# A change to a kernel

A Trainium2 kernel in raw Bass for eight cores. Each change is traced through the code before it is run; then its result is given, and at the end why.

## The reference

~~~python
import jax, jax.numpy as jnp
from jax import lax
import numpy as np
D_MODEL = 1024
BATCH = 4
SEQ = 4096
DEPTH = 1
CHUNK = 64
HEAD_DIM = 64
FOX_HEADS = 8
FOX_WIDTH = FOX_HEADS * HEAD_DIM
SGU_GROUPS = 8
SGU_GROUP_DIM = 64
SGU_WIDTH = SGU_GROUPS * SGU_GROUP_DIM
SGU_LEN = 128
Q_BLOCK = 128
N_BRANCH = 2
D_FF = 4 * D_MODEL
IN_COLS = 3 * FOX_WIDTH + FOX_HEADS + 2 * SGU_WIDTH + N_BRANCH * D_MODEL
EPS = 1e-6
kernel_name = "hybrid_fox_gmlp_gated_block"
def rmsnorm(x, g):
    xf = x.astype(jnp.float32)
    y = xf * lax.rsqrt(jnp.mean(xf * xf, axis=-1, keepdims=True) + EPS)
    return (y * g.astype(jnp.float32)).astype(x.dtype)
def layernorm(x, g, b):
    xf = x.astype(jnp.float32)
    mu = jnp.mean(xf, axis=-1, keepdims=True)
    xc = xf - mu
    y = xc * lax.rsqrt(jnp.mean(xc * xc, axis=-1, keepdims=True) + EPS)
    return (y * g.astype(jnp.float32) + b.astype(jnp.float32)).astype(x.dtype)
def forgetting_attention(q, k, v, logf):
    b, s, h, dh = q.shape
    c = jnp.cumsum(logf, axis=1)
    c_bh = jnp.transpose(c, (0, 2, 1))
    scale = dh ** -0.5
    outs = []
    for i in range(s // Q_BLOCK):
        s0 = i * Q_BLOCK
        e = s0 + Q_BLOCK
        logits = jnp.einsum('bqhd,bkhd->bhqk', q[:, s0:e], k[:, :e]).astype(jnp.float32) * scale
        logits = logits + c_bh[:, :, s0:e, None] - c_bh[:, :, None, :e]
        qpos = s0 + jnp.arange(Q_BLOCK)
        mask = qpos[:, None] >= jnp.arange(e)[None, :]
        logits = jnp.where(mask[None, None], logits, -jnp.inf)
        p = jax.nn.softmax(logits, axis=-1)
        outs.append(jnp.einsum('bhqk,bkhd->bqhd', p.astype(v.dtype), v[:, :e]))
    return jnp.concatenate(outs, axis=1)
def spatial_gating(u, v, ln_g, ln_b, w_s, b_s):
    b, s, _ = v.shape
    v = layernorm(v, ln_g, ln_b)
    vc = v.reshape(b, s // SGU_LEN, SGU_LEN, SGU_GROUPS, SGU_GROUP_DIM)
    chunk_id = jnp.arange(SGU_LEN) // CHUNK
    mask = chunk_id[None, :] <= chunk_id[:, None]
    w = jnp.where(mask[None], w_s, 0)
    mixed = jnp.einsum('gij,bnjgc->bnigc', w, vc) + jnp.transpose(b_s)[None, None, :, :, None]
    return u * mixed.reshape(b, s, SGU_WIDTH)
def setup_inputs(seed: int = 0) -> dict:
    key = jax.random.key(seed)
    ks = jax.random.split(key, 16)
    f32 = jnp.float32
    nrm = lambda k, shape, fan_in: jax.random.normal(k, shape, f32) * (fan_in ** -0.5)
    return {
        "x": jax.random.normal(ks[0], (BATCH, SEQ, D_MODEL), f32),
        "norm1_g": 1.0 + 0.02 * jax.random.normal(ks[1], (DEPTH, D_MODEL), f32),
        "w_in": nrm(ks[2], (DEPTH, D_MODEL, IN_COLS), D_MODEL),
        "b_f": jax.random.uniform(ks[3], (DEPTH, FOX_HEADS), f32, 1.0, 3.0),
        "ln_v_g": 1.0 + 0.02 * jax.random.normal(ks[4], (DEPTH, SGU_WIDTH), f32),
        "ln_v_b": 0.02 * jax.random.normal(ks[5], (DEPTH, SGU_WIDTH), f32),
        "w_sgu": nrm(ks[6], (DEPTH, SGU_GROUPS, SGU_LEN, SGU_LEN), SGU_LEN),
        "b_sgu": 1.0 + 0.1 * jax.random.normal(ks[7], (DEPTH, SGU_GROUPS, SGU_LEN), f32),
        "w_a": nrm(ks[8], (DEPTH, FOX_WIDTH, D_MODEL), FOX_WIDTH),
        "w_b": nrm(ks[9], (DEPTH, SGU_WIDTH, D_MODEL), SGU_WIDTH),
        "w_o": nrm(ks[10], (DEPTH, D_MODEL, D_MODEL), D_MODEL),
        "norm2_g": 1.0 + 0.02 * jax.random.normal(ks[11], (DEPTH, D_MODEL), f32),
        "w_up": nrm(ks[12], (DEPTH, D_MODEL, D_FF), D_MODEL),
        "w_down": nrm(ks[13], (DEPTH, D_FF, D_MODEL), D_FF),
        "normf_g": 1.0 + 0.02 * jax.random.normal(ks[14], (D_MODEL,), f32),
    }
def reference(x, norm1_g, w_in, b_f, ln_v_g, ln_v_b, w_sgu, b_sgu, w_a, w_b, w_o,
              norm2_g, w_up, w_down, normf_g):
    bsz, seq, _ = x.shape
    splits = np.cumsum([FOX_WIDTH, FOX_WIDTH, FOX_WIDTH, FOX_HEADS, SGU_WIDTH, SGU_WIDTH])
    for l in range(DEPTH):
        h = rmsnorm(x, norm1_g[l])
        p = h @ w_in[l]
        q, k, v, f_logit, u, sv, gates = jnp.split(p, splits, axis=-1)
        heads = (bsz, seq, FOX_HEADS, HEAD_DIM)
        logf = jax.nn.log_sigmoid((f_logit + b_f[l]).astype(jnp.float32))
        y_a = forgetting_attention(q.reshape(heads), k.reshape(heads), v.reshape(heads), logf)
        y_a = y_a.reshape(bsz, seq, FOX_WIDTH) @ w_a[l]
        y_b = spatial_gating(jax.nn.gelu(u), jax.nn.gelu(sv), ln_v_g[l], ln_v_b[l],
                             w_sgu[l], b_sgu[l]) @ w_b[l]
        g_a, g_b = jnp.split(gates, N_BRANCH, axis=-1)
        merged = jax.nn.sigmoid(g_a) * y_a + jax.nn.sigmoid(g_b) * y_b
        x = x + merged @ w_o[l]
        h2 = rmsnorm(x, norm2_g[l])
        x = x + jnp.square(jax.nn.relu(h2 @ w_up[l])) @ w_down[l]
    return rmsnorm(x, normf_g)
~~~

## The kernel

This version passes the check below. Parts that the changes do not touch are left out, as marked.

~~~python
import contextlib
from collections import deque
import numpy as np
import concourse.bass as bass
import concourse.mybir as mybir
from concourse.bass_utils import run_bass_kernel_spmd
F32 = mybir.dt.float32
BF16 = mybir.dt.bfloat16
AF = mybir.ActivationFunctionType
ALU = mybir.AluOpType
D = 1024
T = 2048
NH = 8
EPS = 1e-6
NEG = -240000.0
NAUG = 6
NIND = 16
KROWS = 64 + NAUG + NIND
class Buf:
    __slots__ = ("name", "w", "r", "rd", "cnt", "alias")
    def __init__(self, name):
        self.name = name
        self.w = None
        self.r = {}
        self.rd = []
        self.cnt = 0
        self.alias = []
class Op:
    __slots__ = ("eng", "fn", "deps", "sem", "val", "signal", "dma")
    def __init__(self, eng, fn, dma=False):
        self.eng = eng
        self.fn = fn
        self.deps = []
        self.sem = None
        self.val = None
        self.signal = False
        self.dma = dma
class Sched:
    ENGS = ("pe", "act", "dve", "pool", "sp")
    def __init__(self, nc):
        self.nc = nc
        self.ops = {e: [] for e in self.ENGS}
# ... lines 43 to 74 left out
    def op(self, eng, fn, reads=(), writes=()):
        return self._add(Op(eng, fn), reads, writes)
    def dma(self, eng, fn, reads=(), writes=(), sbuf=None):
        o = Op(eng, fn, dma=True)
        o.sem = sbuf
        sbuf.cnt += 1
        o.val = 16 * sbuf.cnt
        return self._add(o, reads, writes)
    def emit(self, stack):
        nc = self.nc
        eng_sem = {e: stack.enter_context(nc.semaphore("s_" + e)) for e in self.ENGS}
        bufsems = {}
        for e in self.ENGS:
            c = 0
            for o in self.ops[e]:
                if o.dma:
                    b = o.sem
                    if id(b) not in bufsems:
                        bufsems[id(b)] = stack.enter_context(nc.semaphore("d_" + b.name))
# ... lines 94 to 123 left out
KB = 1024
OFF_P = 0
OFF_T = 9 * KB
OFF_W = 19 * KB
OFF_HO = 43 * KB
OFF_VP = 75 * KB
OFF_QT = 107 * KB + 512
OFF_KP = 123 * KB + 512
OFF_QP = 139 * KB + 512
OFF_PT = 147 * KB + 512
OFF_X0 = 153 * KB + 512
OFF_X1 = 169 * KB + 512
OFF_SQ = 185 * KB + 512
OFF_HP = 193 * KB + 512
OFF_KS = 201 * KB + 512
OFF_AS = 205 * KB + 512
OFF_MG = OFF_KP
OFF_H2 = 155 * KB + 512
OFF_XR = 187 * KB + 512
ARENA = 207 * KB + 512
C_Q, C_K, C_V, C_F, C_U, C_SV, C_GA, C_GB = 0, 512, 1024, 1536, 1544, 2056, 2568, 3592
CST = 128 * 4
def build():
    nc = bass.Bass("TRN2", target_bir_lowering=False)
    dt_in = lambda n, s: nc.dram_tensor(n, s, F32, kind="ExternalInput").ap()
# ... lines 149 to 166 left out
    out_d = nc.dram_tensor("out", [4, 128, 8 * 512], F32, kind="ExternalOutput").ap()
    scrt_d = nc.dram_tensor("scrt", [4, 128, 4096], BF16, kind="Internal").ap()
    scrk_d = nc.dram_tensor("scrk", [NH * NAUG, 4096], BF16, kind="Internal").ap()
    scrq_d = nc.dram_tensor("scrq", [NH * NAUG, T], BF16, kind="Internal").ap()
    st = contextlib.ExitStack()
    with st:
        S = Sched(nc)
        arena = nc.alloc_sbuf_tensor("arena", [128, ARENA // 4], F32)
# ... lines 175 to 177 left out
        def reg(name, segs, parts=(0, 128)):
            assert name not in Bn, name
            b = Buf(name)
            for n2, (segs2, parts2) in ext.items():
                if parts[0] < parts2[1] and parts2[0] < parts[1]:
                    if any(o1 < o2 + l2 and o2 < o1 + l1 for o1, l1 in segs for o2, l2 in segs2):
                        b.alias.append(Bn[n2])
                        Bn[n2].alias.append(b)
            Bn[name] = b
            ext[name] = (segs, parts)
            return b
        def B(name):
            return Bn[name]
        def at(name, cols, dt, off, bufs=True, parts=(0, 128)):
            nb = cols * (4 if dt == F32 else 2)
            assert off + nb <= ARENA, name
            t = nc.alloc_sbuf_tensor_at(name, [128, cols], dt, offset=base + off)
            if bufs:
                reg(name, [(off, nb)], parts)
            return t
        pcur = [OFF_P]
        def palloc(name, cols, dt):
            nb = (cols * (4 if dt == F32 else 2) + 31) // 32 * 32
            t = at(name, cols, dt, pcur[0])
            pcur[0] += nb
            assert pcur[0] <= OFF_T
            return t
# ... lines 205 to 239 left out
        AK = at("AK", 8 * 48, BF16, sm + 1568)
        AQ = at("AQ", 4 * 48, BF16, sm + 2336)
        WV, WK, WQ = [at(n, 4096, BF16, OFF_W + 8 * KB * i) for i, n in enumerate(("WV", "WK", "WQ"))]
        hown = at("hown", 8 * T, BF16, OFF_HO, False)
        hprev = at("hprev", 8 * 512, BF16, OFF_HP, False)
        for kc in range(8):
# ... lines 246 to 248 left out
        VP = at("VP", 32 * 516, BF16, OFF_VP, False)
# ... lines 250 to 252 left out
        QT = at("QT", 4 * T, BF16, OFF_QT, False)
# ... lines 254 to 265 left out
        PT = [at("PT%d" % i, 1024, BF16, OFF_PT + 2 * KB * i) for i in range(3)]
# ... lines 267 to 271 left out
        for kc in range(8):
# ... lines 273 to 277 left out
        WU, WSV = [at(n, 4096, BF16, OFF_W + 8 * KB * i) for i, n in enumerate(("WU", "WSV"))]
# ... lines 279 to 284 left out
        for I in range(4):
# ... lines 286 to 293 left out
        for dc in range(8):
# ... lines 295 to 299 left out
        for dc in range(8):
# ... lines 301 to 303 left out
        for kc in range(8):
# ... lines 305 to 307 left out
        for kc in range(8):
# ... lines 309 to 319 left out
        pss = nc.alloc_psum_tensor("pss", [128, 8 * 512], F32)
        def ps(b, n=1):
            return pss[:, b * 512:(b + n) * 512]
        PB = []
# ... lines 324 to 328 left out
        def mm(out, lhsT, rhs, start, stop, r, w):
            S.op("pe", lambda e, a=(out, lhsT, rhs, start, stop): e.matmul(a[0], a[1], a[2], start=a[3], stop=a[4]), r, w)
        def act(out, in_, func, r, w, scale=1.0, bias=None):
            if bias is None:
                S.op("act", lambda e, a=(out, in_, func, scale): e.activation(out=a[0], in_=a[1], func=a[2], scale=a[3]), r, w)
            else:
                S.op("act", lambda e, a=(out, in_, func, scale, bias): e.activation(out=a[0], in_=a[1], func=a[2], scale=a[3], bias=a[4]), r, w)
        def acopy(out, in_, r, w):
            S.op("act", lambda e, a=(out, in_): e.copy(a[0], a[1]), r, w)
        def tt(eng, out, in0, in1, op, r, w):
            S.op(eng, lambda e, a=(out, in0, in1, op): e.tensor_tensor(a[0], a[1], a[2], a[3]), r, w)
        def ts(eng, out, in0, s1, s2, op0, op1, r, w):
            S.op(eng, lambda e, a=(out, in0, s1, s2, op0, op1): e.tensor_scalar(a[0], a[1], a[2], a[3], a[4], a[5]), r, w)
        def stt(out, in0, sc, in1, op0, op1, r, w):
            S.op("dve", lambda e, a=(out, in0, sc, in1, op0, op1): e.scalar_tensor_tensor(
                out=a[0], in0=a[1], scalar=a[2], in1=a[3], op0=a[4], op1=a[5]), r, w)
        def cp(eng, out, in_, r, w):
            S.op(eng, lambda e, a=(out, in_): e.tensor_copy(a[0], a[1]), r, w)
        def memset(eng, ap, v, w, r=()):
            S.op(eng, lambda e, a=(ap, v): e.memset(a[0], a[1]), r, w)
        def ld(eng, out, in_, wbuf, r=()):
            S.dma(eng, lambda e, a=(out, in_): e.dma_start(out=a[0], in_=a[1]), r, [wbuf], wbuf)
        order = []
        for I in range(4):
            order += [(1, I), (0, I)]
        def xload(pos, eng="pool"):
            own, I = order[pos]
            src = xown_d if own else xprev_d
            i_ = pos % 2
            for hf in range(4):
                bf = B("xb%d%d" % (i_, hf))
                S.dma(eng, lambda e, a=(xbuf[i_][:, hf * 1024:(hf + 1) * 1024], src[I, :, hf * 1024:(hf + 1) * 1024]): e.dma_start(out=a[0], in_=a[1]),
                      [], [bf], bf if eng == "pool" else Buf("xs%d" % hf))
        memset("dve", epsT[:], EPS, [B("epsT")])
        ld("act", gains[:], gains_d[:, :], B("gains"))
# ... lines 364 to 367 left out
        for i in range(4):
            ld("pool", WV[:, i * 1024:(i + 1) * 1024], wproj_d[0][:, i * 1024:(i + 1) * 1024], B("WV%d" % i), [B("xb03")] if i == 0 else [])
        xload(1)
        ld("pool", WK[:], wproj_d[1], B("WK"))
# ... lines 372 to 390 left out
        def hsl(pos, kc, c0, n):
            own, I = order[pos]
            if own:
                return hown[:, kc * T + I * 512 + c0:kc * T + I * 512 + c0 + n]
            return hprev[:, kc * 512 + c0:kc * 512 + c0 + n]
        def hbuf(pos, kc):
            own, I = order[pos]
            return B("ho%d_%d" % (kc, I)) if own else B("hp%d" % kc)
        ring = [6, 7, 0, 1, 2, 3, 4, 5]
        rk = [0]
        def fbank():
            b = ring[rk[0] % len(ring)]
            rk[0] += 1
            return b
        PASS = 0.2155
        late = deque()
        def later(n, fn):
            late.append([n, fn])
        def flush_late():
            while late:
                late.popleft()[1]()
        def sq_q(pos):
            i_ = pos % 2
            def mk(kc):
                return (0.0, lambda: act(sq[:, kc * 512:(kc + 1) * 512], xbuf[i_][:, kc * 512:(kc + 1) * 512], AF.Square,
                                         [B("xb%d%d" % (i_, kc // 2))], [B("sq%d" % kc)]))
            return [mk(kc) for kc in range(8)]
        rdone, fdone = set(), set()
        def rms_q(pos):
            i_ = pos % 2
            c = {}
            def q(j):
                if j == 0:
                    c["b"] = fbank()
                pb = c["b"]
                for kc in range(4 * j, 4 * j + 4):
                    mm(ps(pb), onesb[:], sq[:, kc * 512:(kc + 1) * 512], kc == 0, kc == 7, [B("sq%d" % kc), B("onesb")], [PB[pb]])
                if j == 1:
                    def fin():
                        act(rstd[i_][:], ps(pb), AF.Ln, [PB[pb], B("epsT")], [B("rstd%d" % i_)], scale=1.0 / 1024.0, bias=epsT[:, 0:1])
                        act(rstd[i_][:], rstd[i_][:], AF.Exp, [B("rstd%d" % i_)], [B("rstd%d" % i_)], scale=-0.5)
                        rdone.add(pos)
                    later(1, fin)
            return [(4 * PASS, lambda: q(0)), (4 * PASS, lambda: q(1))]
        def stt_q(pos):
            i_ = pos % 2
            def mk(kc):
                return (0.0, lambda: stt_1(pos, kc))
            return [mk(kc) for kc in range(8)]
        def stt_1(pos, kc):
            i_ = pos % 2
            while pos not in rdone:
                late.popleft()[1]()
            stt(hsl(pos, kc, 0, 512), xbuf[i_][:, kc * 512:(kc + 1) * 512], g1(kc), rstd[i_][:], ALU.mult, ALU.mult,
                                         [B("xb%d%d" % (i_, kc // 2)), B("rstd%d" % i_), B("gains")], [hbuf(pos, kc)])
        def unit_q(mms, evict):
            c = {}
            def q(j):
                if j == 0:
                    c["b"] = fbank()
                for kc in range(4 * j, 4 * j + 4):
                    mms(c["b"], kc)
                if j == 1:
                    evict(c["b"])
            return [(4 * PASS, lambda: q(0)), (4 * PASS, lambda: q(1))]
        def v_q(pos, blk):
            own, I = order[pos]
            gb = (4 * own + I) * 4 + blk
            def mms(pv, kc):
                mm(ps(pv), hsl(pos, kc, blk * 128, 128), WV[:, kc * 512:(kc + 1) * 512], kc == 0, kc == 7, [hbuf(pos, kc), B("WV%d" % (kc // 2))], [PB[pv]])
            def evict(pv):
                pv4 = ps(pv).rearrange("p (q e d) -> p q e d", e=2, d=64)
                cp("dve", VP4[:, gb, :, 0:64], pv4[:, :, 0, :], [PB[pv]], [B("VP%d" % gb)])
                cp("dve", VP4[:, gb, :, 65:129], pv4[:, :, 1, :], [PB[pv]], [B("VP%d" % gb)])
            return unit_q(mms, evict)
        def f_q(pos):
            own, I = order[pos]
            ci = 4 * own + I
            def q():
                pb = fbank()
                for blk in range(4):
                    for kc in range(8):
                        mm(pss[:, pb * 512 + blk * 8:pb * 512 + blk * 8 + 8], hsl(pos, kc, blk * 128, 128), wf[:, kc * 8:(kc + 1) * 8],
                           kc == 0, kc == 7, [hbuf(pos, kc), B("wf")], [PB[pb]])
                tt("dve", zt[:], pss[:, pb * 512:pb * 512 + 32], bfb[:], ALU.add, [PB[pb], B("bfb")], [B("zt")])
                def fin():
                    act(et[:], zt[:], AF.Exp, [B("zt")], [B("et")], scale=-1.0)
                    act(spt_all[:, ci * 32:(ci + 1) * 32], et[:], AF.Ln, [B("et")], [B("spt%d" % ci)], bias=1.0)
                    fdone.add(pos)
                later(2, fin)
            return [(0.85, q)]
        ksn = [0]
        def kq_q(pos, p, isq):
            own, I = order[pos]
            ci = 4 * own + I
            wt, wn = (WQ, "WQ") if isq else (WK, "WK")
            def mms(pb, kc):
                mm(ps(pb), wt[:, kc * 512 + p * 128:kc * 512 + (p + 1) * 128], hsl(pos, kc, 0, 512), kc == 0, kc == 7, [hbuf(pos, kc), B(wn)], [PB[pb]])
            def evict(pb):
                if isq:
                    cp("dve", QT[:, p * T + I * 512:p * T + (I + 1) * 512], ps(pb), [PB[pb]], [B("QT%d_%d" % (p, I))])
                else:
                    ki = ksn[0] % 4
                    ksn[0] += 1
                    cp("dve", kst[ki][:], ps(pb), [PB[pb]], [B("kst%d" % ki)])
                    S.dma("sp", lambda e, a=(scrt_d[p, :, ci * 512:(ci + 1) * 512], kst[ki][:]): e.dma_start(out=a[0], in_=a[1]),
                          [B("kst%d" % ki)], [B("scrt%d_%d" % (p, ci))], B("kst%d" % ki))
            return unit_q(mms, evict)
        SPA = [B("spt%d" % i) for i in range(8)]
        sp3 = spt_all[:, :].rearrange("p (b h) -> p b h", h=8)
# ... lines 501 to 503 left out
        def fin_tot(c):
            def q():
                while 2 * c not in fdone or 2 * c + 1 not in fdone:
                    late.popleft()[1]()
                pb = fbank()
                for h in range(8):
                    mm(pss[0:32, pb * 512 + h:pb * 512 + h + 1], sp3[:, :, h], onesf[:, 0:1], True, True, SPA + [B("onesf")], [PB[pb]])
                cp("dve", totT[0:32, :], pss[0:32, pb * 512:pb * 512 + 8], [PB[pb]], [B("totT")])
                t_b = totT[0:32, :].unsqueeze(1).broadcast_to([32, 4, 8])
                for o in range(2):
                    b0 = 16 * o + 4 * c
                    tt("dve", xfin[0:32, o * 32:(o + 1) * 32].rearrange("p (b h) -> p b h", h=8),
                       bexp[0:32, b0:b0 + 4].unsqueeze(2).broadcast_to([32, 4, 8]), t_b, ALU.mult, [B("bexp"), B("totT")], [B("xfin")])
            return [(0.5, q)]
        def fin_cum(c):
            def q():
                pb = fbank()
                o = pss[:, pb * 512:pb * 512 + 64]
                mm(o, trif[:], spo[:, :, c * 32:(c + 1) * 32], True, False, [B("trif"), B("spt%d" % c), B("spt%d" % (4 + c))], [PB[pb]])
                mm(o, onesf[0:32, :], xfin[0:32, :], False, True, [B("onesf"), B("xfin")], [PB[pb]])
                cp("dve", hia[:], o, [PB[pb]], [B("hia")])
                tt("dve", r1a[:], o, hia[:], ALU.subtract, [PB[pb], B("hia")], [B("r1a")])
                cp("dve", loa[:], r1a[:], [B("r1a")], [B("loa")])
                tt("dve", r2a[:], r1a[:], loa[:], ALU.subtract, [B("r1a"), B("loa")], [B("r2a")])
                cp("dve", lo2a[:], r2a[:], [B("r2a")], [B("lo2a")])
                for j, (tb, tn) in enumerate(((hia, "hia"), (loa, "loa"), (lo2a, "lo2a"))):
                    v = tb[:, :].rearrange("p (b h) -> p b h", h=8)
                    cp("dve", AK4[:, :, :, 3 + j], v, [B(tn)], [B("AK")])
                    ts("dve", AQ4[:, :, :, j], v[:, 4:8, :], -8.0, None, ALU.mult, ALU.bypass, [B(tn)], [B("AQ")])
            return [(0.5, q)]
        ac = [0]
        def fin_tr(c, kind):
            def q():
                pb = fbank()
                sg = ac[0] % 2
                ac[0] += 1
                src, sn, b0 = (AQ, "AQ", 0) if kind == 2 else (AK, "AK", 4 * kind)
                for b4 in range(4):
                    mm(pss[0:48, pb * 512 + b4 * 128:pb * 512 + (b4 + 1) * 128], src[:, (b0 + b4) * 48:(b0 + b4 + 1) * 48], identb[:], True, True,
                       [B(sn), B("identb")], [PB[pb]])
                cp("dve", astg[sg][0:48, :], pss[0:48, pb * 512:(pb + 1) * 512], [PB[pb]], [B("astg%d" % sg)])
                if kind == 2:
                    dst, dB = scrq_d[:, c * 512:(c + 1) * 512], B("scrq%d" % c)
                else:
                    ci = 4 * kind + c
                    dst, dB = scrk_d[:, ci * 512:(ci + 1) * 512], B("scrk%d" % ci)
                S.dma("sp", lambda e, a=(dst, astg[sg][0:48, :]): e.dma_start(out=a[0], in_=a[1]), [B("astg%d" % sg)], [dB], B("astg%d" % sg))
            return [(0.3, q)]
        def headload(n):
            I, h = divmod(n, NH)
            kb, p, r0 = n % 2, h // 2, 64 * (h % 2)
            w = 512 * (I + 1)
            o2 = lambda ap: ap.rearrange("p (o t) -> p o t", o=2)[:, :, 0:w]
            cs = [o * 4 + i for o in range(2) for i in range(I + 1)]
            qs = slice(I * 512, (I + 1) * 512)
            ld("sp", o2(KpT[kb][0:64, :]), o2(scrt_d[p, r0:r0 + 64, :]), B("Kd%d" % kb), [B("scrt%d_%d" % (p, ci)) for ci in cs])
            ld("sp", QpT[kb][0:64, qs], QT[r0:r0 + 64, p * T + I * 512:p * T + (I + 1) * 512], B("Qd%d" % kb), [B("QT%d_%d" % (p, I))])
            ld("sp", o2(KpT[kb][64:64 + NAUG, :]), o2(scrk_d[h * NAUG:(h + 1) * NAUG, :]), B("Ka%d" % kb), [B("scrk%d" % ci) for ci in cs])
            ld("sp", QpT[kb][64:64 + NAUG, qs], scrq_d[h * NAUG:(h + 1) * NAUG, qs], B("Qa%d" % kb), [B("scrq%d" % I)])
        def lg_q(dc, I, j):
            li = (dc * 4 + I) * 2 + j
            wg = Wg[dc % 2]
            def mms(pb, kc):
                mm(ps(pb), wg[:, j * 1024 + kc * 128:j * 1024 + (kc + 1) * 128], hown[:, kc * T + I * 512:kc * T + (I + 1) * 512], kc == 0, kc == 7,
                   [B("Wg%d" % (dc % 2)), B("ho%d_%d" % (kc, I))], [PB[pb]])
            def evict(pb):
                cp("dve", lg[li][:], ps(pb), [PB[pb]], [B("lg%d" % li)])
            return unit_q(mms, evict)
        def gload(dc):
            ld("pool", Wg[dc % 2][:], wmrg_d[dc][:, 1024:3072], B("Wg%d" % (dc % 2)))
        def sv_q(b):
            I, q_ = divmod(b, 4)
            def mms(pb, kc):
                mm(ps(pb), hown[:, kc * T + b * 128:kc * T + (b + 1) * 128], WSV[:, kc * 512:(kc + 1) * 512], kc == 0, kc == 7,
                   [B("ho%d_%d" % (kc, I)), B("WSV")], [PB[pb]])
            def evict(pb):
                gt, gB = g32[b % 4], B("g32%d" % (b % 4))
                s6, s6B, b4 = st6[b % 2], B("st6%d" % (b % 2)), b % 4
                act(gt[:], ps(pb), AF.Gelu, [PB[pb]], [gB])
                S.op("dve", lambda e, a=(s6[:, 0:6], gt[:]): e.bn_stats(a[0], a[1]), [gB], [s6B])
                S.op("dve", lambda e, a=(mv[b4][:, 0:2], s6[:, 0:6]): e.bn_aggr(a[0], a[1]), [s6B], [B("mv%d" % b4)])
                ts("dve", tv[b4][:], mv[b4][:, 1:2], EPS, None, ALU.add, ALU.bypass, [B("mv%d" % b4)], [B("tv%d" % b4)])
                tt("pool", rsv[b4][:], tv[b4][:], mhalf[:], ALU.pow, [B("tv%d" % b4), B("mhalf")], [B("rsv%d" % b4)])
                def nrm():
                    ts("dve", gt[:], gt[:], mv[b4][:, 0:1], rsv[b4][:, 0:1], ALU.subtract, ALU.mult, [gB, B("mv%d" % b4), B("rsv%d" % b4)], [gB])
                    tt("pool", vln[b4][:], gt[:], lng[:], ALU.mult, [gB, B("lng")], [B("vln%d" % b4)])
                    vdone.add(b)
                later(4, nrm)
            return unit_q(mms, evict)
        vdone = set()
        def u_q(n):
            I, cc = divmod(n, 4)
            def mms(pb, kc):
                mm(ps(pb), WU[:, kc * 512 + cc * 128:kc * 512 + (cc + 1) * 128], hown[:, kc * T + I * 512:kc * T + (I + 1) * 512],
                   kc == 0, kc == 7, [B("WU"), B("ho%d_%d" % (kc, I))], [PB[pb]])
            def evict(pb):
                act(uT[:, cc * T + I * 512:cc * T + (I + 1) * 512], ps(pb), AF.Gelu, [PB[pb]], [B("uT%d_%d" % (I, q_)) for q_ in range(4)])
            return unit_q(mms, evict)
        def mix_q(b):
            def q():
                while b not in vdone:
                    late.popleft()[1]()
                pb = fbank()
                vl, vB = vln[b % 4], B("vln%d" % (b % 4))
                i2 = 0
                for g in range(8):
                    pr, gp = g // 2, g % 2
                    mm(pss[gp * 64:(gp + 1) * 64, pb * 512 + pr * 128:pb * 512 + (pr + 1) * 128], vl[:, g * 64:(g + 1) * 64],
                       wsTb[:, g * 128:(g + 1) * 128], True, True, [vB, B("wsTb")], [PB[pb]])
                tt("dve", stmp[i2][:], ps(pb), bsT[:], ALU.add, [PB[pb], B("bsT")], [B("stmp%d" % i2)])
                uv = uT[:, :].rearrange("p (c t) -> p c t", t=T)[:, :, b * 128:(b + 1) * 128]
                uB = B("uT%d_%d" % (b // 4, b % 4))
                tt("dve", uv, stmp[i2][:, :].rearrange("p (c t) -> p c t", t=128), uv, ALU.mult, [B("stmp%d" % i2), uB], [uB])
            return [(0.6, q)]
        def bias2():
            pb = fbank()
            for g in range(8):
                pr, gp = g // 2, g % 2
                mm(pss[gp * 64:(gp + 1) * 64, pb * 512 + pr * 128:pb * 512 + (pr + 1) * 128], onesb[:, 0:64], wsTb[:, g * 128:(g + 1) * 128], True, True,
                   [B("onesb"), B("wsTb")], [PB[pb]])
            for pr in range(4):
                stt(bsT[:, pr * 128:(pr + 1) * 128], pss[:, pb * 512 + pr * 128:pb * 512 + (pr + 1) * 128], lnbT[:, pr:pr + 1], bsT[:, pr * 128:(pr + 1) * 128],
                    ALU.mult, ALU.add, [PB[pb], B("lnbT"), B("bsT")], [B("bsT")])
        def bundle(dc):
            if dc < NLG:
                ld("pool", Ws[dc][:], wmrg_d[dc][:, 0:1024], B("Ws%d" % dc))
            else:
                ld("pool", Wb[dc % 2][:], wmrg_d[dc], B("Wb%d" % (dc % 2)))
        NLG = 3
        def weave(qs, pieces, per):
            out, pieces = [], list(pieces)
            for q in qs:
                out.append(q)
                out += pieces[:per]
                pieces = pieces[per:]
            return out + pieces
        def step_fill(it):
            if it[0] > 0.0 and late:
                for l_ in late:
                    l_[0] -= 1
                rest = []
                while late:
                    l_ = late.popleft()
                    if l_[0] <= 0:
                        l_[1]()
                    else:
                        rest.append(l_)
                late.extend(rest)
            it[1]()
            return it[0]
        def run(qs):
            for it in qs:
                step_fill(it)
        def ev(fn):
            return [(0.0, fn)]
        def small_loads():
            ld("pool", wsTb[:], wsT_d[:, :], B("wsTb"))
            ld("sp", lng[:], lnv_d[0:1, :].broadcast_to([128, 512]), B("lng"))
            ld("sp", lnbT[:], lnbT_d[:, :], B("lnbT"))
            ld("sp", bsT[:], bsgu_d[:, :], B("bsT"))
        def warm(n):
            pb = fbank()
            for _ in range(n):
                mm(ps(pb), PT[0][:, 0:128], PT[0][:, 0:512], True, True, [B("PT0")], [PB[pb]])
        warm(16)
        run(sq_q(0) + rms_q(0))
        flush_late()
        run(stt_q(0))
        xload(2)
        warm(12)
        vb = [fbank() for _ in range(4)]
        for kc in range(8):
# ... lines 676 to 678 left out
        for blk in range(4):
            pv4 = ps(vb[blk]).rearrange("p (q e d) -> p q e d", e=2, d=64)
            for e in range(2):
                cp("dve", VP4[:, 16 + blk, :, 65 * e:65 * e + 64], pv4[:, :, e, :], [PB[vb[blk]]], [B("VP%d" % (16 + blk))])
        run(f_q(0))
        warm(32)
        run(sq_q(1) + rms_q(1))
        flush_late()
        run(stt_q(1))
        xload(3)
        warm(8)
        run(v_q(1, 0) + v_q(1, 1) + f_q(1) + v_q(1, 2) + fin_tot(0) + v_q(1, 3))
        run(kq_q(0, 0, False) + fin_cum(0) + kq_q(1, 0, False) + kq_q(0, 1, False) + fin_tr(0, 0) + kq_q(0, 2, False) + fin_tr(0, 1) + fin_tr(0, 2))
        run(kq_q(0, 0, True))
        headload(0)
        headload(1)
        run(kq_q(0, 3, False) + kq_q(1, 1, False))
        ring[:] = [5, 6, 7, 4]
        run(weave(kq_q(1, 2, False) + kq_q(1, 3, False), sq_q(2), 2))
        run(kq_q(0, 1, True) + rms_q(2))
        run(weave(kq_q(0, 2, True) + kq_q(0, 3, True), stt_q(2), 2))
        flush_late()
        ring[:] = [5, 6, 7]
        def chunk_list(c):
            o, e = 2 * c, 2 * c + 1
            qs = []
            if c == 1:
                qs += weave(kq_q(o, 0, False) + kq_q(o, 0, True), sq_q(e), 2)
                qs += ev(lambda: xload(o + 2))
                qs += f_q(o) + rms_q(e)
                qs += weave(v_q(o, 0) + v_q(o, 1) + v_q(o, 2) + kq_q(o, 1, False), stt_q(e), 1)
# ... lines 710 to 714 left out
            if c < 3:
                qs += ev(lambda: xload(e + 2))
            qs += vs.pop(0)
            qs += f_q(e)
            qs += kq_q(e, 0, False)
            vs += [v_q(e, blk) for blk in range(4)]
            qs += vs.pop(0)
            qs += fin_tot(c)
            qs += vs.pop(0)
            qs += fin_cum(c)
            qs += vs.pop(0)
            qs += kq_q(o, 1, False) if c > 1 else []
            for kind in range(3):
                qs += fin_tr(c, kind)
                if vs:
                    qs += vs.pop(0)
            while vs:
                qs += vs.pop(0)
            qs += [("ready", c)]
            t1 = kq_q(e, 1, False) + kq_q(o, 1, True) + [("pair", (c, 1))]
            if c < 3:
# ... lines 736 to 742 left out
                if c < 2:
                    qs += ev(lambda: xload(o + 4))
                qs += kq_q(e, 3, False)
                qs += rms_q(e + 2)
            else:
                qs += t1 + kq_q(o, 2, False) + kq_q(e, 2, False) + kq_q(o, 2, True) + [("pair", (c, 2))]
                qs += kq_q(o, 3, False) + kq_q(e, 3, False) + kq_q(o, 3, True)
                qs += [("pair", (c, 3))]
            return qs
        def lg_list():
            qs = []
            for dc in range(NLG):
                for I in range(4):
                    for j in range(2):
                        qs += lg_q(dc, I, j)
                if dc + 2 < NLG:
                    qs += ev(lambda dc=dc: gload(dc + 2))
                if dc == 0:
                    qs += ev(lambda: memset("pool", wsTb[64:128, :].rearrange("p (g i) -> p g i", i=128)[:, :, 0:64], 0.0, [B("wsTb")], [B("wsTb")]))
                    qs += ev(lambda: (ld("pool", WU[:], wproj_d[3], B("WU")), ld("pool", WSV[:], wproj_d[4], B("WSV"))))
            return qs
        fill = deque()
        for c in range(1, 4):
            fill.extend(chunk_list(c))
            if c == 1:
                fill.extend(ev(small_loads))
            fill.append(("win", c))
        fill.extend(lg_list())
        fill.append(("win", 4))
        done = set()
        def pop_fill():
            it = fill.popleft()
            if isinstance(it[0], str):
                done.add(it)
                return 0.0
            return step_fill(it)
        def ensure(marker):
            while marker not in done:
                pop_fill()
        def slab(blk, h):
            b0 = blk * 516 + (h // 2) * 129 + 64 * (h % 2)
            return VP[:, b0:b0 + 65]
        steps = []
        for n in range(4 * NH):
            I = n // NH
# ... lines 788 to 793 left out
            for gi, g in enumerate(gl):
                steps.append((n, g, gi, gi == len(gl) - 1, 2 if gi < len(gl) - 1 else 1))
        G = len(steps)
        def emit_S(k):
            n, g, gi, last, nb = steps[k]
            I = n // NH
            if gi == 0:
                if n % NH == 0 and I > 0:
                    ensure(("ready", I))
            kb = n % 2
            for j, q0, bi, co, dg in g:
                pb = 2 * (k % 2) + bi
                w = 512 - q0
                mm(pss[:, pb * 512 + co:pb * 512 + co + w], KpT[kb][0:KROWS, j * 128:(j + 1) * 128],
                   QpT[kb][0:KROWS, I * 512 + q0:(I + 1) * 512], True, not dg,
                   [B(n_ + "%d" % kb) for n_ in ("Kd", "Ka", "Ki", "Qd", "Qa", "Qi")], [PB[pb]])
                if dg:
                    mm(pss[:, pb * 512 + co:pb * 512 + co + 128], identb[:], trimaskb[:], False, True,
                       [B("identb"), B("trimaskb")], [PB[pb]])
        def emit_E(k):
            n, g, gi, last, nb = steps[k]
            sb = 2 * (k % 2)
            act(PT[k % 3][:, 0:512 * nb], ps(sb, nb), AF.Exp, [PB[sb + i] for i in range(nb)], [B("PT%d" % (k % 3))], scale=0.125)
        pend = []
        def emit_PV(k):
# ... lines 819 to 827 left out
            if last:
                e = h % 2
                ri, yi = n % 2, (n // 2) % 2
                y3 = pss[:, yb * 512:yb * 512 + 260].rearrange("p (q c) -> p q c", c=65)
                dc_, d0 = (0, 1) if e else (64, 0)
                S.op("dve", lambda e_, a=(rec[ri][:, :], y3[:, :, dc_]): e_.reciprocal(a[0], a[1]), [PB[yb]], [B("rec%d" % ri)])
                tt("dve", yst[yi][:, :].rearrange("p (q c) -> p q c", c=128)[:, :, 64 * e:64 * e + 64], y3[:, :, d0:d0 + 64],
                   rec[ri][:, :].unsqueeze(2).broadcast_to([128, 4, 64]), ALU.mult, [PB[yb], B("rec%d" % ri)], [B("yst%d" % yi)])
                if e:
                    def tr():
                        p = h // 2
                        tb = fbank()
                        for qb in range(4):
                            mm(pss[:, tb * 512 + qb * 128:tb * 512 + (qb + 1) * 128], yst[yi][:, qb * 128:(qb + 1) * 128], identb[:], True, True,
                               [B("yst%d" % yi), B("identb")], [PB[tb]])
                        cp("dve", yaT[:, p * T + I * 512:p * T + (I + 1) * 512], ps(tb), [PB[tb]], [B("ya%d_%d" % (p, I))])
                    pend.append((k + 2, tr))
        wsum = [0.0] * 4
        for s_ in steps:
            wsum[s_[0] // NH] += 0.94 if s_[4] == 2 else 0.52
        cost_w, cur, wi = [0.0] * 4, 0.0, 0
        for it in fill:
            if it[0] == "win":
                cost_w[wi] = cur
                wi += 1
                cur = 0.0
            elif not isinstance(it[0], str):
                cur += it[0]
        frac = [1.0, 1.0, 1.0, 0.93]
        emit_S(0)
        emit_S(1)
        acc = 0.0
        for k in range(G):
            n, g, gi, last, nb = steps[k]
            I, h = divmod(n, NH)
            emit_E(k)
            acc += cost_w[I] / wsum[I] / frac[I] * (0.94 if nb == 2 else 0.52)
            while fill and acc > 0.0 and not (fill[0] == ("win", I + 1) and I < 3):
                acc -= pop_fill()
            if I < 3 and fill and fill[0] == ("win", I + 1):
                acc = min(acc, 0.0)
# ... lines 869 to 879 left out
            for p_ in [p_ for p_ in pend if p_[0] <= k]:
                pend.remove(p_)
                p_[1]()
            if k + 1 < G and steps[k + 1][0] // NH != I:
                ensure(("win", I + 1))
                acc = 0.0
                if I == 2:
                    gload(0)
                    gload(1)
        while fill:
            pop_fill()
        flush_late()
        while pend:
            pend.pop(0)[1]()
        ring[:] = [0, 1, 2, 3, 5, 6, 7, 4]
        rk[0] = 0
        for dc in range(NLG + 2):
            bundle(dc)
        run(ev(bias2))
        for b in range(16):
            run(sv_q(b) + u_q(b))
            if b >= 3 and b % 4 == 3:
                run(mix_q(b - 3))
            elif b >= 4 and b % 4 < 3:
                run(mix_q(b // 4 * 4 - 3 + b % 4))
        mk_ = [0]
        def merge_unit(dc, I):
            st_ = dc < NLG
            wt, wB = (Ws[dc], B("Ws%d" % dc)) if st_ else (Wb[dc % 2], B("Wb%d" % (dc % 2)))
            p0 = 4 * (mk_[0] % 2)
            k2 = mk_[0] % 4
            mk_[0] += 1
            if not st_:
                for j in range(2):
                    for kc in range(8):
                        mm(ps(p0 + 2 + j), wt[:, 1024 + j * 1024 + kc * 128:1024 + j * 1024 + (kc + 1) * 128], hown[:, kc * T + I * 512:kc * T + (I + 1) * 512],
                           kc == 0, kc == 7, [wB, B("ho%d_%d" % (kc, I))], [PB[p0 + 2 + j]])
            for kc in range(4):
                mm(ps(p0), wt[:, kc * 128:(kc + 1) * 128], yaT[:, kc * T + I * 512:kc * T + (I + 1) * 512], kc == 0, kc == 3,
                   [wB, B("ya%d_%d" % (kc, I))], [PB[p0]])
            for kc in range(4):
                mm(ps(p0 + 1), wt[:, 512 + kc * 128:512 + (kc + 1) * 128], uT[:, kc * T + I * 512:kc * T + (I + 1) * 512], kc == 0, kc == 3,
                   [wB] + [B("uT%d_%d" % (I, q_)) for q_ in range(4)], [PB[p0 + 1]])
            for j in range(2):
                li = (dc * 4 + I) * 2 + j
                if st_:
                    act(sig[k2][j][:], lg[li][:], AF.Sigmoid, [B("lg%d" % li)], [B("sig%d%d" % (k2, j))])
                else:
                    act(sig[k2][j][:], ps(p0 + 2 + j), AF.Sigmoid, [PB[p0 + 2 + j]], [B("sig%d%d" % (k2, j))])
            for j in range(2):
                tt("dve", sig[k2][j][:], sig[k2][j][:], ps(p0 + j), ALU.mult, [B("sig%d%d" % (k2, j)), PB[p0 + j]], [B("sig%d%d" % (k2, j))])
            tt("pool", mergedT[:, dc * T + I * 512:dc * T + (I + 1) * 512], sig[k2][0][:], sig[k2][1][:], ALU.add,
               [B("sig%d0" % k2), B("sig%d1" % k2)], [B("mg%d_%d" % (dc, I))])
        merge_unit(0, 0)
        merge_unit(0, 1)
        run(mix_q(13) + mix_q(14))
        merge_unit(0, 2)
        run(mix_q(15))
        merge_unit(1, 0)
        merge_unit(1, 1)
        merge_unit(1, 2)
        merge_unit(0, 3)
        merge_unit(1, 3)
        for dc in range(2, 8):
            if dc == 3:
                for i in range(2):
                    ld("pool", Wo[:, i * 4096:(i + 1) * 4096], wo_d[i], B("Wo%d" % i))
            for I in range(4):
                merge_unit(dc, I)
            if dc >= NLG and dc + 2 < 8:
                bundle(dc + 2)
        def ffn_load(e8):
            s = e8 % 2
            ld("pool", fup[s][:], wup_d[e8], B("fup%d" % s))
            ld("pool", fdn[s][:], wdn_d[e8], B("fdn%d" % s))
        def xsl(kc, I):
            return x1T[:, kc * T + I * 512:kc * T + (I + 1) * 512]
        def normA(I):
            for kc in range(8):
                act(sq2[:, kc * 512:(kc + 1) * 512], xsl(kc, I), AF.Square, [B("x1_%d_%d" % (kc, I))], [B("sq2_%d" % kc)], scale=1.0 / 32.0)
        def normB_pieces(I, gfn, dst_fn, dstB_fn, post=None):
            def pre():
                for kc in range(8):
                    mm(ps(7), onesb[:], sq2[:, kc * 512:(kc + 1) * 512], kc == 0, kc == 7, [B("sq2_%d" % kc), B("onesb")], [PB[7]])
                act(rs2[:], ps(7), AF.Ln, [PB[7], B("epsT")], [B("rs2")], bias=epsT[:, 0:1])
                act(rs2[:], rs2[:], AF.Exp, [B("rs2")], [B("rs2")], scale=-0.5)
            def mk(kc):
                def piece():
                    stt(dst_fn(kc), xsl(kc, I), gfn(kc), rs2[:], ALU.mult, ALU.mult, [B("x1_%d_%d" % (kc, I)), B("rs2"), B("gains")], [dstB_fn(kc)])
                    if post is not None:
                        post(kc)
                return piece
            return [pre] + [mk(kc) for kc in range(8)]
        def rms2_pieces(I):
            return normB_pieces(I, g2, lambda kc: h2T[:, kc * T + I * 512:kc * T + (I + 1) * 512], lambda kc: B("h2_%d_%d" % (kc, I)))
        ffn_load(0)
        k = 0
        for I in range(4):
            pcs = rms2_pieces(I - 1) if I >= 1 else []
            for dc in range(8):
                pb = k % 7
                xr, xrB = xres[k % 7], B("xres%d" % (k % 7))
                k += 1
                ld("sp", xr[:], xown_d[I, :, dc * 512:(dc + 1) * 512], xrB)
                for kc in range(8):
                    mm(ps(pb), Wo[:, kc * 1024 + dc * 128:kc * 1024 + (dc + 1) * 128], mergedT[:, kc * T + I * 512:kc * T + (I + 1) * 512],
                       kc == 0, kc == 7, [B("Wo%d" % (kc // 4)), B("mg%d_%d" % (kc, I))], [PB[pb]])
                tt("dve", xsl(dc, I), ps(pb), xr[:], ALU.add, [PB[pb], xrB], [B("x1_%d_%d" % (dc, I))])
                if pcs:
                    pcs.pop(0)()
            while pcs:
                pcs.pop(0)()
            normA(I)
        NF = 32
        def ffn_up(n):
            e8, I = divmod(n, 4)
            s = e8 % 2
            a2 = n % 2
            for fc in range(4):
                for kc in range(8):
                    mm(ps(fc), fup[s][:, kc * 512 + fc * 128:kc * 512 + (fc + 1) * 128], h2T[:, kc * T + I * 512:kc * T + (I + 1) * 512],
                       kc == 0, kc == 7, [B("fup%d" % s), B("h2_%d_%d" % (kc, I))], [PB[fc]])
                act(rl[a2][:, fc * 512:(fc + 1) * 512], ps(fc), AF.Relu, [PB[fc]], [B("rl%d_%d" % (a2, fc))])
                tt("pool", aT[a2][:, fc * 512:(fc + 1) * 512], rl[a2][:, fc * 512:(fc + 1) * 512], rl[a2][:, fc * 512:(fc + 1) * 512], ALU.mult,
                   [B("rl%d_%d" % (a2, fc))], [B("aT%d_%d" % (a2, fc))])
        def ffn_down(n, mid=None):
            mid = list(mid) if mid else []
            e8, I = divmod(n, 4)
            s = e8 % 2
            a2 = n % 2
            for dc in range(8):
                pb = 4 + dc % 4
                for fc in range(4):
                    mm(ps(pb), fdn[s][:, fc * 1024 + dc * 128:fc * 1024 + (dc + 1) * 128], aT[a2][:, fc * 512:(fc + 1) * 512],
                       fc == 0, fc == 3, [B("fdn%d" % s), B("aT%d_%d" % (a2, fc))], [PB[pb]])
                tt("dve", xsl(dc, I), ps(pb), xsl(dc, I), ALU.add, [PB[pb], B("x1_%d_%d" % (dc, I))], [B("x1_%d_%d" % (dc, I))])
                if mid:
                    mid.pop(0)()
        ocnt = [0]
        def final_pieces(I):
            def post(kc):
                oi = ocnt[0] % 4
                S.dma("sp", lambda e, a=(out_d[I, :, kc * 512:(kc + 1) * 512], ostg[oi][:]): e.dma_start(out=a[0], in_=a[1]),
                      [B("ostg%d" % oi)], [], B("ostg%d" % oi))
                ocnt[0] += 1
            return normB_pieces(I, gf, lambda kc: ostg[ocnt[0] % 4][:], lambda kc: B("ostg%d" % (ocnt[0] % 4)), post=post)
        ffn_load(1)
        ffn_up(0)
        for pc in rms2_pieces(3):
            pc()
        for n in range(NF):
            if n + 1 < NF:
                ffn_up(n + 1)
            rest = final_pieces(n - 29) if n >= 29 else []
            ffn_down(n, mid=rest[:8])
            for pc in rest[8:]:
                pc()
            if n % 4 == 3 and n // 4 + 2 < 8:
                ffn_load(n // 4 + 2)
            if n >= 28:
                normA(n - 28)
        for pc in final_pieces(3):
            pc()
        for i in range(4):
            S.op("sp", None, (), [B("ostg%d" % i)])
        S.emit(st)
    return nc
def _consts():
    ident = np.eye(128, dtype=np.float32)
    tri = np.triu(np.ones((128, 128), np.float32))
    ones = np.ones((128, 128), np.float32)
    trimask = np.where(np.arange(128)[:, None] <= np.arange(128)[None, :], 0.0, NEG).astype(np.float32)
    return [ident, tri, ones, trimask]
def _blocks(r):
    own = sorted([4 * j + (0 if r == 0 else 1) for j in range(8)] + [4 * j + (3 if r == 0 else 2) for j in range(8)])
    oth = sorted(set(range(32)) - set(own))
    return own, oth
def make_in_maps(x, norm1_g, w_in, b_f, ln_v_g, ln_v_b, w_sgu, b_sgu, w_a, w_b, w_o, norm2_g, w_up, w_down, normf_g):
# ... lines 1058 to 1067 left out
    common = {
# ... lines 1069 to 1072 left out
        "gains": f(g3), "lnbT": f(f(ln_v_b)[0].reshape(4, 128).T), "b_f": f(np.tile(f(b_f).reshape(1, 8), (1, 4))), "lnv": f(ln_v_g).reshape(1, 512),
# ... lines 1074 to 1080 left out
    for c in range(8):
        b, r = c // 2, c % 2
        own, oth = _blocks(r)
        def gat(blks):
            xt = np.concatenate([x[b, g * 128:(g + 1) * 128, :] for g in blks], axis=0)
            return f(xt.reshape(4, 512, 8, 128).transpose(0, 3, 2, 1).reshape(4, 128, 8 * 512))
        glob = np.array(oth + own)
        before = (glob[:, None] < glob[None, :]).astype(np.float32)
# ... lines 1089 to 1093 left out
        m.update({"xprev": gat(oth), "xown": gat(own), "bexp": f(np.tile(before, (1, 8))), "kind": kind, "qind": qind})
        maps.append(m)
    return maps
_NC_CACHE = {}
# ... lines 1098 to 1106 left out
        own, _ = _blocks(r)
# ... lines 1108 to 1112 left out
~~~

## The check

Each version is built for the chip and then run in the instruction-level simulator with its race detector on. The run must end, and the outputs must be finite and agree with the reference within bounds. A version can fail by a data race, a semaphore race, a deadlock, NaN or inf, wrong values, a read of memory that it has not written, or a refusal by the build. The simulator fills memory that was never written with NaN and refuses most reads of bytes that still belong to an earlier tile.

## Change 1, to the kernel above

~~~diff
--- before.py
+++ after.py
@@ -443,16 +443,16 @@
                 late.popleft()[1]()
             stt(hsl(pos, kc, 0, 512), xbuf[i_][:, kc * 512:(kc + 1) * 512], g1(kc), rstd[i_][:], ALU.mult, ALU.mult,
                                          [B("xb%d%d" % (i_, kc // 2)), B("rstd%d" % i_), B("gains")], [hbuf(pos, kc)])
-        def unit_q(mms, evict):
+        def unit_q(mms, evict, nq=2):
             c = {}
             def q(j):
                 if j == 0:
                     c["b"] = fbank()
-                for kc in range(4 * j, 4 * j + 4):
+                for kc in range(8 // nq * j, 8 // nq * (j + 1)):
                     mms(c["b"], kc)
-                if j == 1:
+                if j == nq - 1:
                     evict(c["b"])
-            return [(4 * PASS, lambda: q(0)), (4 * PASS, lambda: q(1))]
+            return [(8 // nq * PASS, lambda j=j: q(j)) for j in range(nq)]
         def v_q(pos, blk):
             own, I = order[pos]
             gb = (4 * own + I) * 4 + blk
@@ -568,7 +568,7 @@
                    [B("Wg%d" % (dc % 2)), B("ho%d_%d" % (kc, I))], [PB[pb]])
             def evict(pb):
                 cp("dve", lg[li][:], ps(pb), [PB[pb]], [B("lg%d" % li)])
-            return unit_q(mms, evict)
+            return unit_q(mms, evict, 4)
         def gload(dc):
             ld("pool", Wg[dc % 2][:], wmrg_d[dc][:, 1024:3072], B("Wg%d" % (dc % 2)))
         def sv_q(b):
@@ -853,7 +853,7 @@
                 cur = 0.0
             elif not isinstance(it[0], str):
                 cur += it[0]
-        frac = [1.0, 1.0, 1.0, 0.93]
+        frac = [1.0, 1.0, 1.0, 1.0]
         emit_S(0)
         emit_S(1)
         acc = 0.0
@@ -889,15 +889,20 @@
         while fill:
             pop_fill()
         flush_late()
+        ring[:] = [0, 1, 2, 3, 5, 6, 7, 4]
+        rk[0] = 0
+        for dc in range(NLG, NLG + 2):
+            bundle(dc)
+        run(ev(bias2))
+        run(sv_q(0) + sv_q(1))
         while pend:
             pend.pop(0)[1]()
-        ring[:] = [0, 1, 2, 3, 5, 6, 7, 4]
-        rk[0] = 0
-        for dc in range(NLG + 2):
+        for dc in range(NLG):
             bundle(dc)
-        run(ev(bias2))
         for b in range(16):
-            run(sv_q(b) + u_q(b))
+            run(u_q(b))
+            if b + 2 < 16:
+                run(sv_q(b + 2))
             if b >= 3 and b % 4 == 3:
                 run(mix_q(b - 3))
             elif b >= 4 and b % 4 < 3:
@@ -906,7 +911,7 @@
         def merge_unit(dc, I):
             st_ = dc < NLG
             wt, wB = (Ws[dc], B("Ws%d" % dc)) if st_ else (Wb[dc % 2], B("Wb%d" % (dc % 2)))
-            p0 = 4 * (mk_[0] % 2)
+            p0 = 2 * (mk_[0] % 4) if st_ else 4 * (mk_[0] % 2)
             k2 = mk_[0] % 4
             mk_[0] += 1
             if not st_:
@@ -930,16 +935,10 @@
                 tt("dve", sig[k2][j][:], sig[k2][j][:], ps(p0 + j), ALU.mult, [B("sig%d%d" % (k2, j)), PB[p0 + j]], [B("sig%d%d" % (k2, j))])
             tt("pool", mergedT[:, dc * T + I * 512:dc * T + (I + 1) * 512], sig[k2][0][:], sig[k2][1][:], ALU.add,
                [B("sig%d0" % k2), B("sig%d1" % k2)], [B("mg%d_%d" % (dc, I))])
-        merge_unit(0, 0)
-        merge_unit(0, 1)
-        run(mix_q(13) + mix_q(14))
-        merge_unit(0, 2)
-        run(mix_q(15))
-        merge_unit(1, 0)
-        merge_unit(1, 1)
-        merge_unit(1, 2)
-        merge_unit(0, 3)
-        merge_unit(1, 3)
+        for b in (13, 14, 15):
+            run(mix_q(b))
+        for dc, I in ((0, 0), (0, 1), (0, 2), (1, 0), (1, 1), (1, 2), (0, 3), (1, 3)):
+            merge_unit(dc, I)
         for dc in range(2, 8):
             if dc == 3:
                 for i in range(2):
@@ -985,10 +984,8 @@
                     mm(ps(pb), Wo[:, kc * 1024 + dc * 128:kc * 1024 + (dc + 1) * 128], mergedT[:, kc * T + I * 512:kc * T + (I + 1) * 512],
                        kc == 0, kc == 7, [B("Wo%d" % (kc // 4)), B("mg%d_%d" % (kc, I))], [PB[pb]])
                 tt("dve", xsl(dc, I), ps(pb), xr[:], ALU.add, [PB[pb], xrB], [B("x1_%d_%d" % (dc, I))])
-                if pcs:
+                for _ in range((0, 1, 1, 2, 1, 2, 1, 1)[dc] if pcs else 0):
                     pcs.pop(0)()
-            while pcs:
-                pcs.pop(0)()
             normA(I)
         NF = 32
         def ffn_up(n):
@@ -1025,8 +1022,10 @@
             return normB_pieces(I, gf, lambda kc: ostg[ocnt[0] % 4][:], lambda kc: B("ostg%d" % (ocnt[0] % 4)), post=post)
         ffn_load(1)
         ffn_up(0)
-        for pc in rms2_pieces(3):
+        pcs = rms2_pieces(3)
+        for pc in pcs[:5]:
             pc()
+        pcs = pcs[5:]
         for n in range(NF):
             if n + 1 < NF:
                 ffn_up(n + 1)
@@ -1034,6 +1033,8 @@
             ffn_down(n, mid=rest[:8])
             for pc in rest[8:]:
                 pc()
+            while pcs:
+                pcs.pop(0)()
             if n % 4 == 3 and n // 4 + 2 < 8:
                 ffn_load(n // 4 + 2)
             if n >= 28:
~~~

### Trace

1. The hunks, in order.
   - `unit_q` gains `nq=2`; it yields `nq` pieces of `8 // nq` matmuls, and the eviction comes on the last piece.
   - `lg_q` passes 4, so each unit is four pieces of two matmuls.
   - `frac[3]` goes from 0.93 to 1.0.
   - The tail of attention: the ring is set, then bundles 3 and 4 (`Wb1`, `Wb0`), `bias2`, `sv_q(0)` and `sv_q(1)` run before `pend` is drained; bundles 0 to 2 (`Ws`) follow it.
   - The loop over b runs `u_q(b)`, then `sv_q(b + 2)`, then a mix. This touches `vln`, `g32`, `mv`, `tv`, `rsv` (index mod 4) and `st6` (mod 2).
   - `merge_unit` takes PSUM banks `2 * (mk_[0] % 4)` for `st_` units; mixes 13 to 15 come before all merges.
   - The rms2 pieces are spread as (0,1,1,2,1,2,1,1) over dc.
   - `rms2_pieces(3)` is split: five before the FFN loop, four after `ffn_down(0)`.

2. `unit_q`. With nq=2, j=0 covers kc 0..3 and j=1 covers kc 4..7, as before. With nq=4 the pieces cover 0..1, 2..3, 4..5 and 6..7, and `mms` still gets kc==0 as start and kc==7 as stop. `lambda j=j: q(j)` binds each j. Can another user of the ring [5,6,7] take the unit's bank while it is open over four pieces? Units in `lg_list` come one after another, and only a `tr` from `pend` calls `fbank` between pieces. The trs come one per head pair, with `pend.append((k + 2, tr))` delaying each. One call moves to the next of three banks, so the open bank would be reached again only after three calls inside one unit. Steps for a pair number several groups while a unit is four pieces, so that crowding does not arise from the printed pacing.

3. `frac`. It divides the cost rate only; `while fill: pop_fill()` still empties whatever remains.

4. The tail. `tr` reads `yst[yi]` and writes `yaT`; it is now emitted after `sv_q(0)`, `sv_q(1)` and the Wb loads. Do `g32`, `vln` or `Wb` share bytes with `yst`? Their offsets are in lines left out, so this cannot be decided here. `reg` records aliases by byte overlap, but `_add` is left out as well. `tr` draws its bank from the new ring and names it as `PB[tb]`, so its bank use is declared like any other.

5. The loop over b: slots of `vln`. The producer is `nrm`, in `tt("pool", vln[b4][:], ...)` with `b4 = b % 4`, queued by `later(4, nrm)`. The consumer is `mix_q`, with `vl = vln[b % 4]`. The mix conditions give mix(0) at b=3, mix(1) at b=4, mix(2) at b=5, mix(3) at b=6, mix(4) at b=7: always mix(b-3). In the earlier loop sv(b) reused the slot of block b-4, which had been mixed at iteration b-1.

   Now iteration b emits sv(b+2), whose slot last held block b-2, and mix(b-2) comes only at iteration b+1. Question: does the delay of 4 hold `nrm` back until after that mix?

6. The delay by hand, from `step_fill`: each step of positive cost first lowers every counter in `late` and runs those at 0, then runs the step itself.
   - b=2: sv(4) piece 1 queues nrm(4) with count 4. There is no mix at b=2.
   - b=3: u(3) piece 0 gives 3, u(3) piece 1 gives 2, sv(5) piece 0 gives 1, sv(5) piece 1 gives 0. nrm(4) is emitted here and writes `vln[0]`.
   - Still b=3: mix(0) is emitted next. `while b not in vdone` passes, since 0 was added earlier, and `vl` is `vln[0]`, now block 4's values.

   Dependencies follow emission order through the buffer names, so mix(0) is simply ordered after nrm(4). It reads finite, initialised, correctly synchronised data of the wrong block.

7. A middle trip. At b=3, sv(5) piece 1 queues nrm(5) with 4. mix(0) gives 3, u(4) gives 2 and 1, and sv(6) piece 0 gives 0, so `vln[1]` holds block 5 before mix(1) at b=4. The same count repeats through the body of the loop.

   The last trips. nrm(15) is queued at b=13; mix(10) gives 3, u(14) gives 2 and 1, and the step of mix(11) gives 0, so nrm(15) runs inside `step_fill` before mix(11)'s own function. mix(11) therefore reads block 15. mix(12) at b=15 reads slot 0 with no block 16 to overwrite it, and mixes 13 to 15 are right too. Blocks 0 to 11 of 16 are mixed with the v of blocks 4 to 15.

8. The other mod-4 tiles. `g32`, `mv`, `tv` and `rsv` of slot b%4 are needed only until nrm(b), which is emitted at most four positive-cost steps later. sv(b+4) comes two iterations beyond sv(b+2), so these are safe; only `vln` lives on until the mix.

9. `merge_unit` banks. `st_` units mk 0..11 use bank pairs 0/1, 2/3, 4/5 and 6/7, writing only p0 and p0+1. Unit 12 (dc=3) starts at p0=0 and uses 0..3. All are named through `PB`. Mixes 13 to 15 read live slots 1 to 3.

10. The rms2 spread. The counts sum to 9, equal to `[pre]` plus eight pieces, with `pre` first at dc=1. All are emitted before `normA(I)` rewrites sq2. For an empty `pcs` the range is 0.

11. The split of `rms2_pieces(3)`. kc 4..7 of `h2_*_3` are written after `ffn_down(0)`. Their first reader is `ffn_up(3)`, emitted at n=2. `rs2` is not rewritten until `final_pieces`, and `ffn_down(0)` changes only x1 of I=0. Closed.

12. Forecast. Step 6 is certain on every schedule, since it lies in emission order and not in timing. `uv` for 12 of 16 blocks is multiplied by the mix of another block. That enters `y_b` and so `merged` and the output at a size of order one against the right value. Nothing in it is unwritten, unordered or non-finite, and no new operand is illegal. The overlap of step 4 stays undecided. The expected failure is finite but wrong output.

Verdict before the run: it gives wrong values (chance of passing: 3 in 100).

### Result

The version gave wrong values.

~~~text
output 0 (4, 4096, 1024): relative error 3.567e-01 (under 2e-2 is asked for); farthest at (1, 723, 57): 1.9443467855453491 for -0.8717852234840393
~~~

## Trying a fix

Step 6 found this fault: `nrm(b + 2)` refills a `vln` slot before `mix_q(b - 2)` reads it, for blocks 0 to 11. The 3.567e-01 on output 0 fits; position 723 of batch 1 lies in global block 5, own block 2 of its core.

~~~diff
--- before.py
+++ after.py
@@ -902,10 +902,8 @@
         for b in range(16):
             run(u_q(b))
+            if b >= 3:
+                run(mix_q(b - 3))
             if b + 2 < 16:
                 run(sv_q(b + 2))
-            if b >= 3 and b % 4 == 3:
-                run(mix_q(b - 3))
-            elif b >= 4 and b % 4 < 3:
-                run(mix_q(b // 4 * 4 - 3 + b % 4))
         mk_ = [0]
         def merge_unit(dc, I):
~~~

After `sv_q(b + 2)`, the next trip's two `u_q` pieces and its mix lower the count from 4 to 1, so `mix_q(b - 2)` is emitted before `nrm(b + 2)`. `nrm(15)` falls in `u_q(15)`, after `mix_q(11)`. Each mix still follows the `u_q` calls that fill its columns. No tile or bank is added. Step 4 stays undecided: an overlap of `yst` with tiles written before the drain. Chance of passing: 88 in 100.

The patched version passed the check.

The pass confirms that mixing before `sv_q(b + 2)` cures the wrong values; the patched version was not run on a chip. The matmuls of `sv_q(b + 2)` no longer stand between `u_q(b)` and the mix, but the two-block lead stays. The forecast's count of 4 to 1 needs a mix in the next trip, so it starts with nrm(4). No other place shows the slip. The remaining hunks passed together, none tested alone.

## Why change 1 failed

The deciding rule is in the code: slot count against emission order. A slot's next write must be emitted after the last read of the block it holds. Before the change, `mix_q` of block b-4 came in iteration b-1, ahead of `sv_q(b)` itself, so the order held whatever the delay. A chip would compute the same wrong result, since the emitted program itself reads the wrong block.

The trace in hindsight. Steps 5 to 7 decided it, and they hold on a recount.

Step 4 rested on left-out offsets. The patched version keeps the `Wb` loads and both `sv_q` calls ahead of the `pend` drain and passes, so that order did no harm in the check; whether any bytes overlap `yst` stays open. Step 2 closed its bank question on pacing, partly a guess; the patched version keeps `unit_q(mms, evict, 4)` and the 1.0. The merge banks, the spread rms2 pieces and the split `rms2_pieces(3)` also stand in it.

To carry over. When a change makes the producer of a rotating tile run further ahead, count the deferred writes (`later(4, ...)`) step by step and check that the slot's last reader is emitted first; a "done" set that records only the block's own write does not protect the slot against a later block.
